# A change to a kernel

A Trainium2 kernel in raw Bass. Each change is traced through the code before it is run; then its result is given, and at the end why.

## The inputs

From the reference program:

~~~python
D_MODEL = 2048
BATCH = 1
SEQ = 256
DEPTH = 1
CHUNK = 64
N_META = 16
CONV_WIDTH = D_MODEL // 2
CONV_GROUPS = 8
CONV_KERNEL = 31
HEAD_DIM = 128
N_DELTA_HEADS = (D_MODEL // 2) // HEAD_DIM
DELTA_WIDTH = N_DELTA_HEADS * HEAD_DIM
SHORT_CONV = 4
MIX_WIDTH = CONV_WIDTH + DELTA_WIDTH
N_GROUPS = 4
EXPERTS_PER_GROUP = 8
N_EXPERTS = N_GROUPS * EXPERTS_PER_GROUP
TOP_K = 2
D_EXPERT = 512
EPS = 1e-6
IN_COLS = 2 * CONV_WIDTH + 4 * DELTA_WIDTH + 2 * N_DELTA_HEADS
kernel_name = 'hybrid_conformer_deltanet_hmoe'
_drawn_inputs = setup_inputs
def setup_inputs(seed: int = 0) -> dict:
    key = jax.random.key(seed)
    ks = jax.random.split(key, 24)
    f32 = jnp.float32
    def nrm(k, shape, scale):
        return jax.random.normal(k, shape, f32) * scale
    dt = jnp.exp(jax.random.uniform(ks[9], (DEPTH, N_DELTA_HEADS), f32, math.log(1e-3), math.log(1e-1)))
    return {
        'x': nrm(ks[0], (BATCH, SEQ, D_MODEL), 1.0),
        'meta': nrm(ks[1], (N_META, D_MODEL), 1.0),
        'attn_norm': 1.0 + nrm(ks[2], (DEPTH, D_MODEL), 0.02),
        'w_in': nrm(ks[3], (DEPTH, D_MODEL, IN_COLS), D_MODEL ** -0.5),
        'conv_dw_w': nrm(ks[4], (DEPTH, CONV_KERNEL, CONV_WIDTH), CONV_KERNEL ** -0.5),
        'conv_dw_b': nrm(ks[5], (DEPTH, CONV_WIDTH), 0.02),
        'conv_ln_g': 1.0 + nrm(ks[6], (DEPTH, CONV_WIDTH), 0.02),
        'conv_ln_b': nrm(ks[7], (DEPTH, CONV_WIDTH), 0.02),
        'short_conv_w': nrm(ks[8], (DEPTH, SHORT_CONV, 3 * DELTA_WIDTH), SHORT_CONV ** -0.5),
        'a_log': jnp.log(jax.random.uniform(ks[10], (DEPTH, N_DELTA_HEADS), f32, 1.0, 16.0)),
        'dt_bias': dt + jnp.log(-jnp.expm1(-dt)),
        'delta_norm_g': 1.0 + nrm(ks[11], (DEPTH, HEAD_DIM), 0.02),
        'w_out': nrm(ks[12], (DEPTH, MIX_WIDTH, D_MODEL), MIX_WIDTH ** -0.5),
        'ffn_norm': 1.0 + nrm(ks[13], (DEPTH, D_MODEL), 0.02),
        'w_group': nrm(ks[14], (DEPTH, D_MODEL, N_GROUPS), D_MODEL ** -0.5),
        'b_group': nrm(ks[15], (DEPTH, N_GROUPS), 0.01),
        'w_router': nrm(ks[16], (DEPTH, D_MODEL, N_EXPERTS), D_MODEL ** -0.5),
        'b_router': nrm(ks[17], (DEPTH, N_EXPERTS), 0.01),
        'w_gate': nrm(ks[18], (DEPTH, N_EXPERTS, D_MODEL, D_EXPERT), D_MODEL ** -0.5),
        'w_up': nrm(ks[19], (DEPTH, N_EXPERTS, D_MODEL, D_EXPERT), D_MODEL ** -0.5),
        'w_down': nrm(ks[20], (DEPTH, N_EXPERTS, D_EXPERT, D_MODEL), D_EXPERT ** -0.5),
        'final_norm': 1.0 + nrm(ks[21], (D_MODEL,), 0.02),
    }
def setup_inputs(seed=0):
    import zlib
    import numpy as np
    out = dict(_drawn_inputs(seed))
    spreads = {}
    factors = {'attn_norm': 3.403,
     'conv_ln_g': 12.531,
     'conv_ln_b': 24.536,
     'delta_norm_g': 3.714,
     'ffn_norm': 2.875,
     'b_group': 177.141,
     'b_router': 5.294,
     'final_norm': 21.144,
     'conv_dw_b': 3.368}
    for name, (base, spread) in spreads.items():
        noise = np.random.default_rng([zlib.crc32(name.encode()), seed]).standard_normal(out[name].shape)
        drawn = base * np.exp(spread * noise) if base else spread * noise
        out[name] = jnp.asarray(drawn.astype(out[name].dtype))
    for name, factor in factors.items():
        out[name] = (out[name] * factor).astype(out[name].dtype)
    return out
~~~

## The kernel

This version passes the check below. Parts that the changes do not touch are left out, as marked.

~~~python
from contextlib import ExitStack
import concourse.bass as bass
import numpy as np
from concourse import mybir
F32 = mybir.dt.float32
I32 = mybir.dt.int32
U32 = mybir.dt.uint32
ALU = mybir.AluOpType
ACT = mybir.ActivationFunctionType
AX = mybir.AxisListType.X
P = 128
D = 2048
KD = D // P
META = 16
SEQ = 256
TT = SEQ // P
T = META + SEQ
HD = 128
NH = 8
CW = 1024
TAPS = 31
SHORT = 4
# ... lines 23 to 29 left out
EPS = 1e-6
# ... lines 31 to 35 left out
PAIRS = NE // 2
AS_FREED = 16
# ... lines 38 to 46 stand in the diff
    cst = np.zeros((P, C_END), np.float32)
    cst[:, C_ID:C_ID + P] = i == j
# ... lines 49 to 51 left out
    cst[:, C_ONE:C_ONE + P] = 1
    cst[:, C_I64:C_I64 + CAP] = np.arange(CAP)
# ... lines 54 to 59 stand in the diff
    return cst, masks.reshape(P, -1)
def n_levels(c):
    return 4 if c == 0 else 7
# ... lines 63 to 83 left out
JOIN = len(LEVELS) - 1
PE_AT, ACT_AT, DVE_AT, POOL_AT = (delta_counts(e) for e in ("pe", "act", "dve", "pool"))
# ... lines 86 to 104 left out
TILES = tile_order()
LAST_C = [max(n for n, tl in enumerate(TILES) if tl[0] == "c" and tl[1] % 8 // 4 == hh) for hh in range(2)]
LAST_V = [max(n for n, tl in enumerate(TILES) if tl[0] == "c" and tl[1] // 4 == 4 + hh) for hh in range(2)]
C_ORDER = [tl[1] for tl in TILES if tl[0] == "c"]
# ... lines 109 to 119 left out
    for c, hh in GROUPS:
        q = max(q, 4 * ((LAST_C[hh] + 1) if c else (LAST_V[hh] + 2)) + 2)
        for event in delta_events("pe", c):
# ... lines 123 to 142 left out
def hybrid_kernel(nc, x, meta, attn_norm, w_in, conv_dw_w, conv_dw_b, conv_ln_g, conv_ln_b, short_conv_w,
                  a_log, dt_bias, delta_norm_g, w_out, ffn_norm, w_group, b_group, w_router, b_router,
                  w_gate, w_up, w_down, final_norm, cst_in, masks_in, out):
    with ExitStack() as ctx:
# ... lines 147 to 154 left out
        region_s = sb("region_s", 1536)
        region_m = sb("region_m", 4096 + 4 * T + BANK)
        cst = sb("cst", C_END)
# ... lines 158 to 166 left out
        small = sb("small", 416)
        rounds_i = sb("rounds_i", 2, I32)
        idx_u = sb("idx_u", 32, U32)
        banks = [ctx.enter_context(nc.psum_tensor(f"bank{i}", [P, BANK], F32))[:, :] for i in range(8)]
        slot = [ring[:, SLOT * s:SLOT * (s + 1)] for s in range(SLOTS)]
        region_q, region_y = region_qy[:, 0:QKV * (T + 3)], region_qy[:, QKV * (T + 3):]
        gate_e, conv_acc = region_m[:, 4096:4096 + 2 * T], region_m[:, 4096 + 2 * T:4096 + 4 * T]
# ... lines 174 to 176 left out
        ident, upper, lower = cst[:, C_ID:C_ID + P], cst[:, C_UP:C_UP + P], cst[:, C_LOW:C_LOW + P]
        supper, ones = cst[:, C_SUP:C_SUP + P], cst[:, C_ONE:C_ONE + P]
        mask3 = masks[:, :].rearrange("p (l n) -> p l n", n=P)
        g_attn, g_ffn, g_delta = cols[:, 0:16], cols[:, 16:32], cols[:, 32:33]
# ... lines 181 to 186 left out
        raw = region_q.rearrange("p (c t) -> p c t", t=T + 3)
        glu = region_y.rearrange("p (c t) -> p c t", t=HISTORY + T)
        mixT = region_m[:, 0:4096].rearrange("p (c t) -> p c t", t=SEQ)
        def temp(n, base=region_h):
            return base[:, BANK * n:BANK * (n + 1)].rearrange("p (h n) -> p h n", h=4)
        k_tok, r_tok, scratch, decay, att, ug, x_inv, y_inv = (temp(n) for n in range(8))
        rhs_part = rows[:, :].rearrange("p (h n) -> p h n", h=4)
        state = region_s[:, 0:1024].rearrange("p (h n) -> p h n", h=8)
        lmask = [temp(2, region_s), lmask1.rearrange("p (h n) -> p h n", h=4)]
        w_tok = lmask[1]
        o_tok = ug
        h_res = region_h[:, :].rearrange("p (t n) -> p t n", t=TT)
        un = region_u[:, 0:4096].rearrange("p (t n) -> p t n", t=TT)
        uTf = [region_s[:, BANK * i:BANK * (i + 1)].rearrange("p (k t) -> p k t", k=4) for i in range(2)]
# ... lines 201 to 209 stand in the diff
        ypair = region_m[:, 2816:4864]
        hs = region_s[:, 0:FE // 2]
# ... lines 212 to 222 left out
        ba_tok = small[:, 8:56].rearrange("p (c n) -> p c n", c=3)
        beta = small[:, 56:80].rearrange("p (c n) -> p c n", c=3)
        gdec = small[:, 80:104].rearrange("p (c n) -> p c n", c=3)
# ... lines 226 to 228 left out
        egs = small[:, 160:232].rearrange("p (c n) -> p c n", c=3)
        kk, rk, qq, rq = (small[:, 232 + 4 * i:236 + 4 * i] for i in range(4))
        coef_s, coef_a, coef_b, coef_o = (small[:, 248 + 4 * i:252 + 4 * i] for i in range(4))
        oo, ro, rq2, lnt = (small[:, 264 + 4 * i:268 + 4 * i] for i in range(4))
        lnq = small[:, 280:284]
# ... lines 234 to 295 left out
        ba_copied = sem("ba_copied")
        ba_turned = sem("ba_turned")
        gate_act = sem("gate_act")
        gate_dve = sem("gate_dve")
        gsum_done = sem("gsum_done")
        gexp_ready = sem("gexp_ready")
# ... lines 302 to 308 left out
        delta_pe = sem("delta_pe")
        delta_act = sem("delta_act")
        delta_dve = sem("delta_dve")
        delta_pool = sem("delta_pool")
# ... lines 313 to 358 left out
            def then(self, ins):
                ins.then_inc(self.s, 1)
                self.n += 1
                return ins
            def settle(self):
                self.eng.wait_ge(self.s, self.base + self.n)
        def b4(ap, n=P):
            return ap.unsqueeze(2).to_broadcast([ap.shape[0], 4, n])
        def m4(ap):
            return ap.unsqueeze(1).to_broadcast([ap.shape[0], 4, ap.shape[1]])
        bk = [b_[:, :].rearrange("p (h n) -> p h n", h=4) for b_ in banks]
# ... lines 370 to 541 left out
        def _(pe):
# ... lines 543 to 574 left out
            def gate_products():
                pe.wait_ge(later_loaded, 16 * N_LATER)
                pe.wait_ge(zeroed, 4)
                for k in range(KD):
                    side = 32 * (k % 4)
                    last = mm(banks[4][side:side + 32, 0:T], w_ba[:, 16 * k:16 * k + 32], uT[:, k, :],
                              start=k < 4, stop=k >= KD - 4)
# ... lines 582 to 593 stand in the diff
                    last = mm(banks[6][:, o + 16:o + 24], ones[0:m, :], gdec[0:m, c, :], start=True, stop=True)
                last.then_inc(gsum_done, 1)
            def project(n, b, j, width):
                if n >= 2:
                    pe.wait_ge((tile_read0, tile_read1)[n % 2], n // 2)
                for g in range(4):
# ... lines 600 to 611 left out
                        last.then_inc(tile_done, 1)
# ... lines 613 to 620 stand in the diff
                    t0, m = CHUNKS[c]
                    heads = [(j, 4 * hh + j) for j in range(4)]
                    pe.wait_ge(silu_done, QKV // 2 * hh + (12 if c else 8))
                    q_, k_, v_ = (lambda h, o=o: raw[:, o + h, SHORT - 1 + t0:SHORT - 1 + t0 + m] for o in (0, 8, 16))
# ... lines 625 to 635 stand in the diff
                    pe.wait_ge(delta_dve, DVE_AT[(g, "turn")])
# ... lines 637 to 666 stand in the diff
                                for b_, lo in zip(A_BANKS, HALVES):
                                    last = mm(bk[b_][lo, j, lo], lmask[v % 2][lo, j, lo], y_inv[lo, j, lo],
                                              start=True, stop=True)
                        last.then_inc(delta_pe, 1)
                        yield
                        pe.wait_ge(delta_act, ACT_AT[(g, f"a{v}")])
# ... lines 673 to 684 stand in the diff
                                for b_, lo in zip(Y_BANKS, HALVES):
# ... lines 686 to 688 left out
                        last.then_inc(delta_pe, 1)
                        yield
                    pe.wait_ge(delta_dve, DVE_AT[(g, f"b{n_levels(c) - 1}")])
                    for j, h in heads:
                        last = mm(bk[7][0:m, j, :], y_inv[0:m, j, 0:m], r_tok[0:m, j, :], start=True, stop=True)
# ... lines 694 to 713 stand in the diff
                for quarter, _ in enumerate(project(n, b, j, SEQ if kind == "z" else T - unused(kind, ch))):
# ... lines 715 to 989 left out
        def _(act):
# ... lines 991 to 998 left out
            def ln_exp_table():
                use_table("natural_log_exp_and_others")
# ... lines 1001 to 1026 left out
            for i in UT_BY_ACT:
                t, g = i // 4, i % 4
                act.wait_ge(x_turned, 2 + i)
                for k in range(4):
                    last = act_fn(uT[:, 4 * g + k, META + P * t:META + P * (t + 1)], bk[2 + i % 5][:, k, :], ACT.Copy,
                                  scale=g_attn[:, 4 * g + k:4 * g + k + 1])
                last.then_inc(ut_act, 1)
            def take_raw(n, i):
# ... lines 1035 to 1037 left out
                skip = unused("c", C_ORDER[i])
                act_fn(raw[:, C_ORDER[i], SHORT - 1 + skip:], banks[n % 2][:, 0:T - skip], ACT.Copy).then_inc(
# ... lines 1040 to 1047 stand in the diff
                act.wait_ge(gate_dve, 2)
                act_fn(tb[:, :, :], ta[:, :, :], ACT.Exp, scale=-1.0).then_inc(gate_act, 1)
                act_fn(beta[:, :, :], ba_tok[:, :, 0:NH], ACT.Exp, scale=-1.0).then_inc(gate_act, 1)
                act.wait_ge(later_loaded, 16 * N_LATER)
                act_fn(ea, alog_b[:, :], ACT.Exp).then_inc(gate_act, 1)
                act.wait_ge(gate_act, 1)
                act_fn(ta[:, :, :], tb[:, :, :], ACT.Ln, bias=1.0).then_inc(gate_act, 1)
# ... lines 1055 to 1097 stand in the diff
                                last = act_fn(scratch[lo, :, lo], bk[b_][lo, :, lo], ACT.Copy)
                        last.then_inc(delta_act, 1)
                        yield
                        yield
# ... lines 1102 to 1116 stand in the diff
                if m >= 2:
                    act.wait_ge(gated, m - 1)
# ... lines 1119 to 1249 left out
        def _(dve):
            tt, ts, stt = dve.tensor_tensor, dve.tensor_scalar, dve.scalar_tensor_tensor
            own = Order(dve, order_dve)
            def step(ins):
                own.then(ins)
                own.settle()
# ... lines 1256 to 1291 left out
                dve.wait_ge(cols_ready, 2)
            def gates():
# ... lines 1294 to 1300 stand in the diff
                dve.wait_ge(gate_dve, 1)
                stt(out=ta[:, :, :], in0=tb[:, :, :], scalar=-1.0, in1=tb[:, :, :], op0=ALU.mult, op1=ALU.max)
                ts(gdec[:, :, :], tb[:, :, :], 0.0, None, ALU.max).then_inc(gate_dve, 1)
                dve.wait_ge(gate_act, 4)
                tt(gdec[:, :, :], gdec[:, :, :], ta[:, :, :], ALU.add).then_inc(gate_dve, 1)
                dve.wait_ge(gate_dve, 3)
                stt(out=gdec[:, :, :], in0=gdec[:, :, :], scalar=-1.0, in1=ea.unsqueeze(1).to_broadcast([P, 3, NH]),
                    op0=ALU.mult, op1=ALU.mult).then_inc(gate_dve, 1)
# ... lines 1309 to 1314 stand in the diff
                acc = conv_acc[:, T * (i % 2) + t0:T * (i % 2 + 1)]
# ... lines 1316 to 1319 left out
                for j in range(1, SHORT):
                    ins = stt(out=acc, in0=raw[:, ch, j + t0:j + T], scalar=short_w[:, j, ch:ch + 1], in1=acc,
                              op0=ALU.mult, op1=ALU.add)
                    if j < SHORT - 1:
# ... lines 1324 to 1374 stand in the diff
                                tt(x_inv[lo, :, lo], x_inv[lo, :, lo], bk[b_][lo, :, lo], ALU.subtract)
                            for b_, lo in zip(Y_BANKS, HALVES):
                                last = tt(y_inv[lo, :, lo], y_inv[lo, :, lo], bk[b_][lo, :, lo], ALU.subtract)
                        last.then_inc(delta_dve, 1)
# ... lines 1379 to 1412 stand in the diff
                        for j in (j0, j0 + 1):
# ... lines 1414 to 1417 left out
                            stt(out=acc, in0=glu[:, j, tap:tap + SEQ], scalar=dw_w[:, tap, j:j + 1],
                                in1=acc if tap else cols[:, 33 + j:34 + j].to_broadcast([P, SEQ]),
                                op0=ALU.mult, op1=ALU.add).then_inc(conv_tap, 1)
                yield 8
            n_gated = n_silu_z = 0
            back_done = set()
# ... lines 1424 to 1456 left out
            for n, (kind, j, _, _) in enumerate(TILES):
# ... lines 1458 to 1463 left out
                        some_taps(0 if event == "decay" else TAPS_BETWEEN if event else 2 * TAPS_BETWEEN)
# ... lines 1465 to 1469 left out
                elif kind in "az":
                    gate(n, kind, j, m_gate)
# ... lines 1472 to 1478 stand in the diff
                some_taps(TAPS_BETWEEN)
            some_taps(TAPS * 8)
            for i in range(4):
                pr = mixT[:, 2 * i:2 * i + 2, :]
                dve.wait_ge(ln_pe, i + 1)
                stt(out=pr, in0=banks[4 + i][:, :].rearrange("p (c n) -> p c n", c=2), scalar=-1.0 / P, in1=pr,
                    op0=ALU.mult, op1=ALU.add).then_inc(ln_dve, 1)
# ... lines 1486 to 1673 left out
        def _(pool):
            pool.memset(region_h[:, 0:P + BANK], 0.0).then_inc(warm_zeroed, 1)
            pool.memset(glu[:, :, 0:HISTORY], 0.0).then_inc(zeroed, 1)
            pool.memset(ba_tok[:, :, :], 0.0).then_inc(zeroed, 1)
# ... lines 1678 to 1680 left out
            pool.memset(raw[:, :, 0:SHORT - 1], 0.0).then_inc(zeroed, 1)
            def delta():
                for g in GROUPS:
                    c, hh = g
# ... lines 1685 to 1691 stand in the diff
                            pool.wait_ge(delta_dve, DVE_AT[(g, "att")])
                            args = (att[0:m], att[0:m], m4(upper[0:m, 0:m]))
                        elif event == "fade":
                            args = (state[:, hs4], state[:, hs4], b4(egs[:, c, 16 + 4 * hh:20 + 4 * hh]))
                        else:
                            v = int(event[4:])
                            if v == 0:
                                pool.wait_ge(delta_dve, DVE_AT[(g, "decay")])
                            elif v == 2:
                                pool.wait_ge(delta_dve, DVE_AT[(g, "lvl0")])
# ... lines 1702 to 1715 stand in the diff
            first_added = pool.value_load(rounds_i[0:1, 1:2], min_val=8 * PAIRS - 7, max_val=8 * PAIRS * (SEQ // CAP) - 7)
# ... lines 1717 to 1724 left out
def kernel(**inputs):
# ... lines 1726 to 1730 left out
    arrays, args = {}, []
    named = [(n, _np.ascontiguousarray(inputs[n])) for n in _INS]
    named += list(zip(("cst_in", "masks_in"), shape_constants()))
    for name, a in named:
        arrays[f"in_{name}_dram"] = a
        args.append(nc.dram_tensor(f"in_{name}_dram", a.shape, _mybir.dt.from_np(a.dtype), kind="ExternalInput").ap())
    args.append(nc.dram_tensor("out_0_dram", (1, SEQ, D), F32, kind="ExternalOutput").ap())
# ... lines 1738 to 1740 left out
~~~

## The check

Each version is built for the chip and then run in the instruction-level simulator with its race detector on. The run must end, and the outputs must be finite and agree with the reference within bounds. A version can fail by a data race, a semaphore race, a deadlock, NaN or inf, wrong values, a read of memory that it has not written, or a refusal by the build. The simulator fills memory that was never written with NaN and refuses most reads of bytes that still belong to an earlier tile. The race detector takes semaphore waits and drains, with what follows from them, as order. Queue order serves between TensorE's matmuls and transposes, except in the row-tile case below; on another engine it does not order a compute instruction's write after an earlier compute instruction's read, whatever the distance. It also counts as data races, when nothing orders them, two engines on one PSUM bank and 32-partition quadrant, reads included; two matmuls from different row tiles of one tiling mode into one bank and quadrant; and two Pool instructions in which different Q7 cores both read or both write the same 16 partitions, the cores being counted from each operand's start partition. A wait on an engine's compute instruction covers its earlier compute instructions. Most reads of SBUF or PSUM bytes last written under another tensor's name are refused, padding included.

## Change 1, to the kernel above

~~~diff
--- before.py
+++ after.py
@@ -38,9 +38,11 @@
 HISTORY = TAPS - 1 - META
 C_ID, C_UP, C_LOW, C_SUP, C_ONE, C_I64, C_I32, C_FOLD = 0, 128, 256, 384, 512, 640, 704, 736
 C_FOLD4 = 736 + 36
-C_END = C_FOLD4 + 16
+C_HEAD = C_FOLD4 + 16
+C_END = C_HEAD + 4
 LEVELS = [1, 2, 4, 8, 16, 32, 64]
 CHUNKS = [(0, META), (META, P), (META + P, P)]
+PK = 4 * META
 GROUPS = [(c, hh) for hh in range(2) for c in range(3)]
 def shape_constants():
     i, j = np.arange(P)[:, None], np.arange(P)[None, :]
@@ -54,6 +56,7 @@
     cst[:, C_I32:C_I32 + NE] = np.arange(NE)
     cst[:, C_FOLD:C_FOLD + 36] = i % CAP == np.arange(36)
     cst[:, C_FOLD4:C_FOLD4 + 16] = i % 32 == np.arange(16)
+    cst[:, C_HEAD:C_HEAD + 4] = i // META == np.arange(4)
     masks = np.zeros((P, len(LEVELS), P), np.float32)
     for n, b in enumerate(LEVELS):
         masks[:, n] = (i // (2 * b) == j // (2 * b)) & (i // b % 2 == 1) & (j // b % 2 == 0)
@@ -201,9 +204,14 @@
         w_slots = slot + [region_q[:, SLOT * i:SLOT * (i + 1)] for i in range(3)] + [region_y[:, 0:SLOT]]
         uTe = region_m[:, 768:2816].rearrange("p (k n) -> p k n", n=P)
         baT = region_s[:, 0:T]
+        kv0 = region_s[:, 512:512 + 2 * PK]
         lgT = rows[:, 0:SEQ]
         fold = cst[:, C_FOLD:C_FOLD + 36]
         fold4 = cst[:, C_FOLD4:C_FOLD4 + 16]
+        of_head = cst[0:PK, C_HEAD:C_HEAD + 4]
+        baT0 = region_s[:, T:T + PK]
+        g_pk, beta_pk = small[0:PK, 400:402], small[0:PK, 402:404]
+        head_part = small[0:PK, 404:412].rearrange("p (s j) -> p s j", s=2)
         logits_tok = [banks[2][:, SEQ + 36 * t:SEQ + 36 * (t + 1)] for t in range(TT)]
         ranks = banks[3][:, 0:3 * NE]
         ln_sq = [region_u[:, 2 * SEQ * i:2 * SEQ * (i + 1)].rearrange("p (c n) -> p c n", c=2) for i in range(4)]
@@ -582,12 +590,15 @@
                 last.then_inc(ba_done, 1)
             def gate_turns():
                 pe.wait_ge(ba_copied, 1)
-                for c, (t0, m) in enumerate(CHUNKS):
+                mm(banks[5][0:PK, 0:16], baT0, fold4, start=True, stop=True)
+                for c, (t0, m) in list(enumerate(CHUNKS))[1:]:
                     last = mm(banks[5][0:m, 16 * c:16 * (c + 1)], baT[:, t0:t0 + m], fold4, start=True, stop=True)
                 last.then_inc(ba_turned, 1)
             def decay_sums():
-                pe.wait_ge(gate_dve, 6)
-                for c, (t0, m) in enumerate(CHUNKS):
+                pe.wait_ge(gate_dve, 8)
+                for v in range(4):
+                    mm(banks[6][0:PK, 0:2], mask3[0:PK, v, 0:PK], g_pk, start=v == 0, stop=v == 3)
+                for c, (t0, m) in list(enumerate(CHUNKS))[1:]:
                     o = 24 * c
                     mm(banks[6][0:m, o:o + 8], upper[0:m, 0:m], gdec[0:m, c, :], start=True, stop=True)
                     mm(banks[6][0:m, o + 8:o + 16], lower[0:m, 0:m], gdec[0:m, c, :], start=True, stop=True)
@@ -613,8 +624,43 @@
                     elif j == 3:
                         last.then_inc(slot_free[s], 1)
                     yield
+            def delta_packed(g):
+                rows4 = slice(0, PK)
+                k4, v4 = kv0[:, 0:PK], kv0[:, PK:2 * PK]
+                tr(banks[2][rows4, 0:P], k4, ident)
+                tr(banks[3][rows4, 0:P], v4, ident)
+                mm(banks[5][rows4, 0:PK], k4, k4, start=True, stop=True).then_inc(delta_pe, 1)
+                yield
+                pe.wait_ge(delta_dve, DVE_AT[(g, "turn")])
+                pe.wait_ge(delta_act, ACT_AT[(g, "turn")])
+                mm(banks[6][rows4, 0:PK], ug[rows4, 0, 0:PK], lower[rows4, 0:PK], start=True, stop=True).then_inc(delta_pe, 1)
+                yield
+                pe.wait_ge(delta_pool, POOL_AT[(g, "mask0")])
+                tr(banks[3][rows4, 0:PK], lmask[0][rows4, 0, 0:PK], ident[rows4, 0:PK]).then_inc(delta_pe, 1)
+                yield
+                for v in range(1, n_levels(0)):
+                    pe.wait_ge(delta_pool, POOL_AT[(g, f"mask{v}")])
+                    pe.wait_ge(delta_dve, DVE_AT[(g, "lvl0" if v == 1 else f"b{v - 1}")])
+                    mm(banks[3][rows4, 0:PK], lmask[v % 2][rows4, 0, 0:PK], y_inv[rows4, 0, 0:PK],
+                       start=True, stop=True).then_inc(delta_pe, 1)
+                    yield
+                    pe.wait_ge(delta_act, ACT_AT[(g, f"a{v}")])
+                    if v == 1:
+                        pe.wait_ge(delta_dve, DVE_AT[(g, "rhs")])
+                    last = mm(banks[4][rows4, 0:PK], x_inv[rows4, 0, 0:PK], scratch[rows4, 0, 0:PK], start=True, stop=True)
+                    if v < n_levels(0) - 1:
+                        last = mm(banks[6][rows4, 0:PK], scratch[rows4, 0, 0:PK], x_inv[rows4, 0, 0:PK], start=True, stop=True)
+                    last.then_inc(delta_pe, 1)
+                    yield
+                pe.wait_ge(delta_dve, DVE_AT[(g, f"b{n_levels(0) - 1}")])
+                mm(banks[7][rows4, 0:P], y_inv[rows4, 0, 0:PK], r_tok[rows4, 0, :], start=True, stop=True).then_inc(delta_pe, 1)
+                yield
+                pe.wait_ge(delta_act, ACT_AT[(g, "solve")])
+                pe.wait_ge(delta_pool, POOL_AT[(g, "keys")])
+                mm(banks[6], k_tok[rows4, 0, :], w_tok[rows4], start=True, stop=True).then_inc(delta_pe, 1)
+                yield
             def delta():
-                pe.wait_ge(gexp_ready, 9)
+                pe.wait_ge(gexp_ready, 7)
                 prev = None
                 for g in GROUPS:
                     c, hh = g
@@ -625,11 +671,15 @@
                     if prev:
                         pe.wait_ge(delta_dve, DVE_AT[(prev, delta_events("dve", prev[0])[-1])])
                         pe.wait_ge(delta_act, ACT_AT[(prev, delta_events("act", prev[0])[-1])])
+                    if c == 0:
+                        for _ in delta_packed(g):
+                            yield
+                        prev = g
+                        continue
                     for j, h in heads:
                         tr(bk[2][0:m, j, :], k_(h), ident)
                         tr(bk[3][0:m, j, :], v_(h), ident)
-                        if c:
-                            tr(bk[4][0:m, j, :], q_(h), ident)
+                        tr(bk[4][0:m, j, :], q_(h), ident)
                         last = mm(bk[5][0:m, j, 0:m], k_(h), k_(h), start=True, stop=True)
                     last.then_inc(delta_pe, 1)
                     yield
@@ -637,30 +687,25 @@
                     pe.wait_ge(delta_act, ACT_AT[(g, "turn")])
                     for j, h in heads:
                         last = mm(bk[6][0:m, j, 0:m], ug[0:m, j, 0:m], lower[0:m, 0:m], start=True, stop=True)
-                    if c:
-                        mm(banks[7][0:m, :], lower[0:m, 0:m], ug[0:m, :, 0:m], start=True, stop=True)
-                        for j, h in heads:
-                            last = mm(bk[2][0:m, j, 0:m], k_(h), q_(h), start=True, stop=True)
+                    mm(banks[7][0:m, :], lower[0:m, 0:m], ug[0:m, :, 0:m], start=True, stop=True)
+                    for j, h in heads:
+                        last = mm(bk[2][0:m, j, 0:m], k_(h), q_(h), start=True, stop=True)
                     last.then_inc(delta_pe, 1)
                     yield
                     pe.wait_ge(delta_pool, POOL_AT[(g, "mask0")])
                     for j, h in heads:
                         last = tr(bk[3][0:m, j, 0:m], lmask[0][0:m, j, 0:m], ident[0:m, 0:m])
-                    if c:
-                        pe.wait_ge(delta_dve, DVE_AT[(g, "att")])
-                        for j, h in heads:
-                            mm(bk[5][:, j, :], k_(h), state[:, h, :], start=True, stop=True)
-                            last = mm(bk[2][:, j, :], q_(h), state[:, h, :], start=True, stop=True)
+                    pe.wait_ge(delta_dve, DVE_AT[(g, "att")])
+                    for j, h in heads:
+                        mm(bk[5][:, j, :], k_(h), state[:, h, :], start=True, stop=True)
+                        last = mm(bk[2][:, j, :], q_(h), state[:, h, :], start=True, stop=True)
                     last.then_inc(delta_pe, 1)
                     yield
                     for v in range(1, n_levels(c)):
                         pe.wait_ge(delta_pool, POOL_AT[(g, f"mask{v}")])
                         pe.wait_ge(delta_dve, DVE_AT[(g, "lvl0" if v == 1 else f"b{v - 1}")])
                         for j, h in heads:
-                            if c == 0:
-                                last = mm(bk[3][0:m, j, 0:m], lmask[v % 2][0:m, j, 0:m], y_inv[0:m, j, 0:m],
-                                          start=True, stop=True)
-                            elif v == JOIN:
+                            if v == JOIN:
                                 last = mm(bk[3][0:CAP, j, CAP:P], lmask[v % 2][CAP:P, j, 0:CAP], y_inv[CAP:P, j, CAP:P],
                                           start=True, stop=True)
                             else:
@@ -673,12 +718,7 @@
                         if v == 1:
                             pe.wait_ge(delta_dve, DVE_AT[(g, "rhs")])
                         for j, h in heads:
-                            if c == 0:
-                                last = mm(bk[4][0:m, j, 0:m], x_inv[0:m, j, 0:m], scratch[0:m, j, 0:m], start=True, stop=True)
-                                if v < n_levels(c) - 1:
-                                    last = mm(bk[6][0:m, j, 0:m], scratch[0:m, j, 0:m], x_inv[0:m, j, 0:m],
-                                              start=True, stop=True)
-                            elif v == JOIN:
+                            if v == JOIN:
                                 last = mm(bk[4][0:CAP, j, CAP:P], x_inv[0:CAP, j, 0:CAP], scratch[0:CAP, j, CAP:P],
                                           start=True, stop=True)
                             else:
@@ -694,20 +734,18 @@
                     last.then_inc(delta_pe, 1)
                     yield
                     pe.wait_ge(delta_act, ACT_AT[(g, "solve")])
-                    pe.wait_ge(delta_pool, POOL_AT[(g, "scores" if c else "keys")])
+                    pe.wait_ge(delta_pool, POOL_AT[(g, "scores")])
                     for j, h in heads:
                         if c < 2:
                             last = mm(bk[6][:, j, :], k_tok[0:m, j, :], w_tok[0:m, j, :], start=True, stop=True)
-                        if c:
-                            last = mm(bk[4][:, j, :], att[0:m, j, 0:m], w_tok[0:m, j, :], start=True, stop=True)
+                        last = mm(bk[4][:, j, :], att[0:m, j, 0:m], w_tok[0:m, j, :], start=True, stop=True)
                     last.then_inc(delta_pe, 1)
                     yield
-                    if c:
-                        pe.wait_ge(delta_dve, DVE_AT[(g, "scale")])
-                        for j, h in heads:
-                            last = tr(bk[3][:, j, :], o_tok[:, j, :], ident)
-                        last.then_inc(delta_pe, 1)
-                        yield
+                    pe.wait_ge(delta_dve, DVE_AT[(g, "scale")])
+                    for j, h in heads:
+                        last = tr(bk[3][:, j, :], o_tok[:, j, :], ident)
+                    last.then_inc(delta_pe, 1)
+                    yield
                     prev = g
             steps = delta()
             for n, (kind, ch, b, j) in enumerate(TILES):
@@ -1040,8 +1078,13 @@
                     (tile_read0, tile_read1)[n % 2], 1)
             def silu_raw(i):
                 act.wait_ge(short_done, i + 1)
-                t0 = META if C_ORDER[i] < NH else 0
-                act_fn(raw[:, C_ORDER[i], SHORT - 1 + t0:], conv_acc[:, T * (i % 2) + t0:T * (i % 2 + 1)], ACT.Silu
+                ch = C_ORDER[i]
+                if ch >= NH:
+                    if ch % NH >= 4:
+                        act.wait_ge(delta_pe, PE_AT[((0, 0), "turn")])
+                    to = PK * (ch // NH - 1) + META * (ch % 4)
+                    act_fn(kv0[:, to:to + META], conv_acc[:, T * (i % 2):T * (i % 2) + META], ACT.Silu)
+                act_fn(raw[:, ch, SHORT - 1 + META:], conv_acc[:, T * (i % 2) + META:T * (i % 2 + 1)], ACT.Silu
                        ).then_inc(silu_done, 1)
             def gate_logits():
                 ln_exp_table()
@@ -1055,43 +1098,68 @@
             def decays():
                 ln_exp_table()
                 act.wait_ge(gsum_done, 1)
-                for c, (_, m) in enumerate(CHUNKS):
+                act_fn(egs[0:PK, 0, 0:2], banks[6][0:PK, 0:2], ACT.Exp).then_inc(gexp_ready, 1)
+                for c, (_, m) in list(enumerate(CHUNKS))[1:]:
                     for at, n_ in ((0, m), (8, m), (16, P)):
                         act_fn(egs[0:n_, c, at:at + 8], banks[6][0:n_, 24 * c + at:24 * c + at + 8], ACT.Exp
                                ).then_inc(gexp_ready, 1)
+            def delta_packed(g):
+                rows4 = slice(0, PK)
+                act.wait_ge(delta_pe, PE_AT[(g, "turn")])
+                act_fn(k_tok[rows4, 0, :], banks[2][rows4, 0:P], ACT.Copy)
+                act_fn(r_tok[rows4, 0, :], banks[3][rows4, 0:P], ACT.Copy)
+                act_fn(scratch[rows4, 0, :], banks[2][rows4, 0:P], ACT.Square).then_inc(delta_act, 1)
+                yield
+                ln_exp_table()
+                act.wait_ge(delta_dve, DVE_AT[(g, "turn")])
+                own.then(act_fn(lnt[rows4, 0:1], kk[rows4, 0:1], ACT.Ln, bias=EPS))
+                own.settle()
+                own.then(act_fn(rk[rows4, 0:1], lnt[rows4, 0:1], ACT.Exp, scale=-0.5))
+                act.wait_ge(delta_pe, PE_AT[(g, "decay")])
+                act_fn(decay[rows4, 0, 0:PK], banks[6][rows4, 0:PK], ACT.Exp).then_inc(delta_act, 1)
+                yield
+                yield
+                for v in range(1, n_levels(0)):
+                    act.wait_ge(delta_pe, PE_AT[(g, f"a{v}")])
+                    act_fn(scratch[rows4, 0, 0:PK], banks[3][rows4, 0:PK], ACT.Copy).then_inc(delta_act, 1)
+                    yield
+                    yield
+                act.wait_ge(delta_pe, PE_AT[(g, "solve")])
+                for j in range(4):
+                    last = act_fn(w_tok[rows4, j, :], banks[7][rows4, 0:P], ACT.Copy, scale=of_head[:, j:j + 1])
+                last.then_inc(delta_act, 1)
+                yield
+                yield
             def delta():
                 for g in GROUPS:
                     c, hh = g
                     t0, m = CHUNKS[c]
+                    if c == 0:
+                        for _ in delta_packed(g):
+                            yield
+                        continue
                     act.wait_ge(delta_pe, PE_AT[(g, "turn")])
                     act_fn(k_tok[0:m], bk[2][0:m], ACT.Copy)
                     act_fn(r_tok[0:m], bk[3][0:m], ACT.Copy)
-                    last = act_fn(scratch[0:m], bk[2][0:m], ACT.Square)
-                    if c:
-                        last = act_fn(x_inv[0:m], bk[4][0:m], ACT.Square)
-                    last.then_inc(delta_act, 1)
+                    act_fn(scratch[0:m], bk[2][0:m], ACT.Square)
+                    act_fn(x_inv[0:m], bk[4][0:m], ACT.Square).then_inc(delta_act, 1)
                     yield
                     ln_exp_table()
                     act.wait_ge(delta_dve, DVE_AT[(g, "turn")])
                     own.then(act_fn(lnt[0:m], kk[0:m], ACT.Ln, bias=EPS))
-                    if c:
-                        own.then(act_fn(lnq[0:m], qq[0:m], ACT.Ln, bias=EPS))
+                    own.then(act_fn(lnq[0:m], qq[0:m], ACT.Ln, bias=EPS))
                     own.settle()
                     own.then(act_fn(rk[0:m], lnt[0:m], ACT.Exp, scale=-0.5))
-                    if c:
-                        own.then(act_fn(rq[0:m], lnq[0:m], ACT.Exp, scale=-0.5))
-                        own.then(act_fn(rq2[0:m], lnq[0:m], ACT.Exp, scale=-1.0))
+                    own.then(act_fn(rq[0:m], lnq[0:m], ACT.Exp, scale=-0.5))
+                    own.then(act_fn(rq2[0:m], lnq[0:m], ACT.Exp, scale=-1.0))
                     act.wait_ge(delta_pe, PE_AT[(g, "decay")])
                     act_fn(decay[0:m, :, 0:m], bk[6][0:m, :, 0:m], ACT.Exp).then_inc(delta_act, 1)
-                    if c:
-                        act_fn(att[0:m, :, 0:m], bk[7][0:m, :, 0:m], ACT.Exp).then_inc(delta_act, 1)
+                    act_fn(att[0:m, :, 0:m], bk[7][0:m, :, 0:m], ACT.Exp).then_inc(delta_act, 1)
                     yield
                     yield
                     for v in range(1, n_levels(c)):
                         act.wait_ge(delta_pe, PE_AT[(g, f"a{v}")])
-                        if c == 0:
-                            last = act_fn(scratch[0:m, :, 0:m], bk[3][0:m, :, 0:m], ACT.Copy)
-                        elif v == JOIN:
+                        if v == JOIN:
                             last = act_fn(scratch[0:CAP, :, CAP:P], bk[3][0:CAP, :, CAP:P], ACT.Copy)
                         else:
                             for b_, lo in zip(A_BANKS, HALVES):
@@ -1102,15 +1170,13 @@
                     act.wait_ge(delta_pe, PE_AT[(g, "solve")])
                     act_fn(w_tok[0:m], bk[7][0:m], ACT.Copy).then_inc(delta_act, 1)
                     yield
-                    if c:
-                        ln_exp_table()
-                        act.wait_ge(delta_dve, DVE_AT[(g, "apply")])
-                        own.then(act_fn(lnt[0:m], oo[0:m], ACT.Ln, bias=EPS))
-                        own.settle()
-                        act_fn(ro[0:m], lnt[0:m], ACT.Exp, scale=-0.5).then_inc(delta_act, 1)
-                    yield
-                    if c:
-                        yield
+                    ln_exp_table()
+                    act.wait_ge(delta_dve, DVE_AT[(g, "apply")])
+                    own.then(act_fn(lnt[0:m], oo[0:m], ACT.Ln, bias=EPS))
+                    own.settle()
+                    act_fn(ro[0:m], lnt[0:m], ACT.Exp, scale=-0.5).then_inc(delta_act, 1)
+                    yield
+                    yield
             def gate(n, kind, m):
                 use_table("silu_and_others" if kind == "z" else "sigmoid_and_others")
                 act.wait_ge(tile_done, n + 1)
@@ -1294,7 +1360,7 @@
                 dve.wait_ge(ba_turned, 1)
                 dve.wait_ge(zeroed, 5)
                 dve.wait_ge(later_loaded, 16 * N_LATER)
-                dve.tensor_copy(ba_tok[0:META, 0, :], banks[5][0:META, 0:16])
+                dve.tensor_copy(ba_tok[0:PK, 0, :], banks[5][0:PK, 0:16])
                 step(dve.tensor_copy(ba_tok[:, 1:3, :], banks[5][:, 16:48].rearrange("p (c n) -> p c n", c=2)))
                 dtb3 = dt_b[:, :].unsqueeze(1).to_broadcast([P, 3, NH])
                 tt(tb[:, :, :], ba_tok[:, :, NH:], dtb3, ALU.add).then_inc(gate_dve, 1)
@@ -1309,6 +1375,12 @@
                 ts(beta[:, :, :], beta[:, :, :], 1.0, None, ALU.add).then_inc(gate_dve, 1)
                 dve.wait_ge(gate_dve, 5)
                 dve.reciprocal(beta[:, :, :], beta[:, :, :]).then_inc(gate_dve, 1)
+                dve.wait_ge(gate_dve, 6)
+                for n, (one, all_) in enumerate(((g_pk, gdec), (beta_pk, beta))):
+                    step(tt(head_part, all_[0:PK, 0, :].rearrange("p (s j) -> p s j", s=2),
+                            of_head.unsqueeze(1).to_broadcast([PK, 2, 4]), ALU.mult))
+                    dve.tensor_reduce(one, head_part, AX, ALU.add).then_inc(gate_dve, 1)
+                    dve.wait_ge(gate_dve, 7 + n)
             def short_conv(n, i):
                 ch = C_ORDER[i]
                 t0 = META if ch < NH else 0
@@ -1324,51 +1396,75 @@
                         step(ins)
                     else:
                         ins.then_inc(short_done, 1)
+            def delta_packed(g):
+                hh, rows4 = g[1], slice(0, PK)
+                dve.wait_ge(delta_pe, PE_AT[(g, "turn")])
+                ts(ug[rows4, 0, 0:PK], upper[rows4, 0:PK], g_pk[:, hh:hh + 1], None, ALU.mult)
+                dve.wait_ge(delta_act, ACT_AT[(g, "turn")])
+                dve.tensor_reduce(kk[rows4, 0:1], scratch[rows4, 0, :], AX, ALU.add).then_inc(delta_dve, 1)
+                yield
+                dve.wait_ge(delta_act, ACT_AT[(g, "decay")])
+                own.then(tt(decay[rows4, 0, 0:PK], decay[rows4, 0, 0:PK], banks[5][rows4, 0:PK], ALU.mult))
+                step(tt(coef_b[rows4, 0:1], beta_pk[:, hh:hh + 1], rk[rows4, 0:1], ALU.mult))
+                step(tt(coef_s[rows4, 0:1], coef_b[rows4, 0:1], rk[rows4, 0:1], ALU.mult))
+                ts(decay[rows4, 0, 0:PK], decay[rows4, 0, 0:PK], coef_s[rows4, 0:1], None, ALU.mult).then_inc(delta_dve, 1)
+                yield
+                dve.wait_ge(delta_pe, PE_AT[(g, "lvl0")])
+                tt(y_inv[rows4, 0, 0:PK], ident[rows4, 0:PK], banks[3][rows4, 0:PK], ALU.subtract)
+                tt(x_inv[rows4, 0, 0:PK], ident[rows4, 0:PK], lmask[0][rows4, 0, 0:PK], ALU.subtract).then_inc(delta_dve, 1)
+                yield
+                ts(r_tok[rows4, 0, :], r_tok[rows4, 0, :], coef_b[rows4, 0:1], None, ALU.mult).then_inc(delta_dve, 1)
+                for v in range(1, n_levels(0)):
+                    yield
+                    dve.wait_ge(delta_pe, PE_AT[(g, f"b{v}")])
+                    if v < n_levels(0) - 1:
+                        tt(x_inv[rows4, 0, 0:PK], x_inv[rows4, 0, 0:PK], banks[6][rows4, 0:PK], ALU.subtract)
+                    tt(y_inv[rows4, 0, 0:PK], y_inv[rows4, 0, 0:PK], banks[4][rows4, 0:PK], ALU.subtract).then_inc(delta_dve, 1)
+                    yield
+                yield
+                dve.wait_ge(delta_pe, PE_AT[(g, "apply")])
+                dve.tensor_copy(state[:, 4 * hh:4 * hh + 4], bk[6]).then_inc(delta_dve, 1)
+                yield
             def delta():
-                dve.wait_ge(gexp_ready, 9)
+                dve.wait_ge(gexp_ready, 7)
                 for g in GROUPS:
                     c, hh = g
                     t0, m = CHUNKS[c]
                     hs4 = slice(4 * hh, 4 * hh + 4)
+                    if c == 0:
+                        for _ in delta_packed(g):
+                            yield
+                        continue
                     e_up = egs[0:m, c, hs4]
                     dve.wait_ge(delta_pe, PE_AT[(g, "turn")])
                     tt(ug[0:m, :, 0:m], m4(upper[0:m, 0:m]), b4(gdec[0:m, c, hs4], m), ALU.mult)
                     dve.wait_ge(delta_act, ACT_AT[(g, "turn")])
-                    last = dve.tensor_reduce(kk[0:m], scratch[0:m], AX, ALU.add)
-                    if c:
-                        last = dve.tensor_reduce(qq[0:m], x_inv[0:m], AX, ALU.add)
-                    last.then_inc(delta_dve, 1)
+                    dve.tensor_reduce(kk[0:m], scratch[0:m], AX, ALU.add)
+                    dve.tensor_reduce(qq[0:m], x_inv[0:m], AX, ALU.add).then_inc(delta_dve, 1)
                     yield
                     dve.wait_ge(delta_act, ACT_AT[(g, "decay")])
                     own.then(tt(decay[0:m, :, 0:m], decay[0:m, :, 0:m], bk[5][0:m, :, 0:m], ALU.mult))
                     own.then(tt(coef_b[0:m], beta[0:m, c, hs4], rk[0:m], ALU.mult))
-                    if c:
-                        tt(coef_a[0:m], e_up, rk[0:m], ALU.mult)
+                    tt(coef_a[0:m], e_up, rk[0:m], ALU.mult)
                     own.settle()
                     step(tt(coef_s[0:m], coef_b[0:m], rk[0:m], ALU.mult))
                     tt(decay[0:m, :, 0:m], decay[0:m, :, 0:m], b4(coef_s[0:m], m), ALU.mult).then_inc(delta_dve, 1)
-                    if c:
-                        dve.wait_ge(delta_act, ACT_AT[(g, "att")])
-                        tt(att[0:m, :, 0:m], att[0:m, :, 0:m], bk[2][0:m, :, 0:m], ALU.mult).then_inc(delta_dve, 1)
+                    dve.wait_ge(delta_act, ACT_AT[(g, "att")])
+                    tt(att[0:m, :, 0:m], att[0:m, :, 0:m], bk[2][0:m, :, 0:m], ALU.mult).then_inc(delta_dve, 1)
                     yield
                     dve.wait_ge(delta_pe, PE_AT[(g, "lvl0")])
                     tt(y_inv[0:m, :, 0:m], m4(ident[0:m, 0:m]), bk[3][0:m, :, 0:m], ALU.subtract)
                     tt(x_inv[0:m, :, 0:m], m4(ident[0:m, 0:m]), lmask[0][0:m, :, 0:m], ALU.subtract).then_inc(delta_dve, 1)
                     yield
-                    if c:
-                        step(tt(rhs_part[0:m], bk[5][0:m], b4(coef_a[0:m]), ALU.mult))
-                        own.then(tt(r_tok[0:m], r_tok[0:m], rhs_part[0:m], ALU.subtract))
-                        tt(o_tok[0:m], bk[2][0:m], b4(e_up), ALU.mult)
-                        own.settle()
+                    step(tt(rhs_part[0:m], bk[5][0:m], b4(coef_a[0:m]), ALU.mult))
+                    own.then(tt(r_tok[0:m], r_tok[0:m], rhs_part[0:m], ALU.subtract))
+                    tt(o_tok[0:m], bk[2][0:m], b4(e_up), ALU.mult)
+                    own.settle()
                     tt(r_tok[0:m], r_tok[0:m], b4(coef_b[0:m]), ALU.mult).then_inc(delta_dve, 1)
                     for v in range(1, n_levels(c)):
                         yield
                         dve.wait_ge(delta_pe, PE_AT[(g, f"b{v}")])
-                        if c == 0:
-                            if v < n_levels(c) - 1:
-                                tt(x_inv[0:m, :, 0:m], x_inv[0:m, :, 0:m], bk[6][0:m, :, 0:m], ALU.subtract)
-                            last = tt(y_inv[0:m, :, 0:m], y_inv[0:m, :, 0:m], bk[4][0:m, :, 0:m], ALU.subtract)
-                        elif v == JOIN:
+                        if v == JOIN:
                             last = tt(y_inv[0:CAP, :, CAP:P], y_inv[0:CAP, :, CAP:P], bk[4][0:CAP, :, CAP:P], ALU.subtract)
                         else:
                             for b_, lo in zip(X_BANKS, HALVES[:1 if v == JOIN - 1 else 2]):
@@ -1379,34 +1475,30 @@
                         yield
                     yield
                     dve.wait_ge(delta_pe, PE_AT[(g, "apply")])
-                    if c:
-                        step(tt(o_tok, o_tok, bk[4], ALU.add))
-                        step(tt(scratch, o_tok, o_tok, ALU.mult))
-                        step(dve.tensor_reduce(oo, scratch, AX, ALU.add))
-                        ins = stt(out=oo, in0=oo, scalar=1.0 / HD ** 2, in1=rq2, op0=ALU.mult, op1=ALU.mult)
-                        if c == 2:
-                            ins.then_inc(delta_dve, 1)
-                        else:
-                            dve.wait_ge(delta_pool, POOL_AT[(g, "fade")])
-                            tt(state[:, hs4], state[:, hs4], bk[6], ALU.add).then_inc(delta_dve, 1)
-                        dve.wait_ge(delta_act, ACT_AT[(g, "norm")])
-                        step(stt(out=coef_o, in0=ro, scalar=HD ** -0.5, in1=rq, op0=ALU.mult, op1=ALU.mult))
-                        tt(o_tok, o_tok, b4(coef_o), ALU.mult).then_inc(delta_dve, 1)
-                        yield
-                        dve.wait_ge(delta_pe, PE_AT[(g, "back")])
-                        n_z = min(max(n_silu_z - 4 * hh, 0), 4)
-                        z4 = mixT[:, 8 + 4 * hh:12 + 4 * hh, t0 - META:t0 - META + P]
-                        if n_z:
-                            last = stt(out=z4[:, 0:n_z], in0=bk[3][:, 0:n_z], scalar=g_delta, in1=z4[:, 0:n_z],
-                                       op0=ALU.mult, op1=ALU.mult)
-                        if n_z < 4:
-                            last = ts(z4[:, n_z:], bk[3][:, n_z:], g_delta, None, ALU.mult)
-                        last.then_inc(delta_dve, 1)
-                        back_done.add(g)
-                        yield
+                    step(tt(o_tok, o_tok, bk[4], ALU.add))
+                    step(tt(scratch, o_tok, o_tok, ALU.mult))
+                    step(dve.tensor_reduce(oo, scratch, AX, ALU.add))
+                    ins = stt(out=oo, in0=oo, scalar=1.0 / HD ** 2, in1=rq2, op0=ALU.mult, op1=ALU.mult)
+                    if c == 2:
+                        ins.then_inc(delta_dve, 1)
                     else:
-                        dve.tensor_copy(state[:, hs4], bk[6]).then_inc(delta_dve, 1)
-                        yield
+                        dve.wait_ge(delta_pool, POOL_AT[(g, "fade")])
+                        tt(state[:, hs4], state[:, hs4], bk[6], ALU.add).then_inc(delta_dve, 1)
+                    dve.wait_ge(delta_act, ACT_AT[(g, "norm")])
+                    step(stt(out=coef_o, in0=ro, scalar=HD ** -0.5, in1=rq, op0=ALU.mult, op1=ALU.mult))
+                    tt(o_tok, o_tok, b4(coef_o), ALU.mult).then_inc(delta_dve, 1)
+                    yield
+                    dve.wait_ge(delta_pe, PE_AT[(g, "back")])
+                    n_z = min(max(n_silu_z - 4 * hh, 0), 4)
+                    z4 = mixT[:, 8 + 4 * hh:12 + 4 * hh, t0 - META:t0 - META + P]
+                    if n_z:
+                        last = stt(out=z4[:, 0:n_z], in0=bk[3][:, 0:n_z], scalar=g_delta, in1=z4[:, 0:n_z],
+                                   op0=ALU.mult, op1=ALU.mult)
+                    if n_z < 4:
+                        last = ts(z4[:, n_z:], bk[3][:, n_z:], g_delta, None, ALU.mult)
+                    last.then_inc(delta_dve, 1)
+                    back_done.add(g)
+                    yield
             def conv():
                 for j0 in range(0, 8, 2):
                     for tap in range(TAPS):
@@ -1472,7 +1564,9 @@
                     m_gate += 1
                 if n == 10:
                     dve.wait_ge(ba_done, 1)
-                    dve.tensor_copy(baT, banks[4][:, 0:T]).then_inc(ba_copied, 1)
+                    dve.tensor_copy(baT, banks[4][:, 0:T])
+                    dve.tensor_copy(baT0.rearrange("p (j t) -> p j t", j=4),
+                                    banks[4][:, 0:META].unsqueeze(1).to_broadcast([P, 4, META])).then_inc(ba_copied, 1)
                 if n == 11:
                     gates()
             for _ in steps:
@@ -1685,7 +1779,10 @@
                     m = CHUNKS[c][1]
                     hs4 = slice(4 * hh, 4 * hh + 4)
                     for event in delta_events("pool", c):
-                        if event == "keys":
+                        if event == "keys" and c == 0:
+                            pool.wait_ge(delta_act, ACT_AT[(g, "turn")])
+                            args = (k_tok[0:PK, 0, :], k_tok[0:PK, 0, :], egs[0:PK, 0, hh:hh + 1].to_broadcast([PK, P]))
+                        elif event == "keys":
                             pool.wait_ge(delta_act, ACT_AT[(g, "turn")])
                             args = (k_tok[0:m], k_tok[0:m], b4(egs[0:m, c, 8 + 4 * hh:12 + 4 * hh]))
                         elif event == "scores":
@@ -1702,14 +1799,16 @@
                                 pool.wait_ge(delta_pe, PE_AT[(g, "lvl0")])
                             elif v > 2:
                                 pool.wait_ge(delta_pe, PE_AT[(g, f"a{v - 2}")])
-                            if v == JOIN:
+                            if c == 0:
+                                args = (lmask[v % 2][0:PK, 0, 0:PK], decay[0:PK, 0, 0:PK], mask3[0:PK, v, 0:PK])
+                            elif v == JOIN:
                                 args = (lmask[v % 2][0:m, :, 0:CAP], decay[0:m, :, 0:CAP], m4(mask3[0:m, v, 0:CAP]))
                             else:
                                 args = (lmask[v % 2][0:m, :, 0:m], decay[0:m, :, 0:m], m4(mask3[0:m, v, 0:m]))
                         pool.tensor_tensor(*args, ALU.mult).then_inc(delta_pool, 1)
                         yield
             pool.wait_ge(later_loaded, 16 * N_LATER)
-            pool.wait_ge(gexp_ready, 9)
+            pool.wait_ge(gexp_ready, 7)
             for _ in delta():
                 pass
             read_rounds(pool)
~~~

### Trace

1. The diff, hunk by hunk.
 - Constants: `C_HEAD` = 788, `C_END` = 792, `PK` = 64, and a one-hot head column block in `cst`.
 - Views: `kv0` = region_s[512:640], `baT0` = region_s[272:336], `g_pk`/`beta_pk`/`head_part` = small[400:412].
 - PE: `gate_turns`, `decay_sums`, new `delta_packed`, wait counts 9→7 and 6→8, `if c` branches folded.
 - ACT: `silu_raw`, `decays`, `delta_packed`, and the folded `delta`.
 - DVE: `gates`, `delta_packed`, the folded `delta`, and a second copy at n == 10.
 - Pool: packed `keys` and packed masks, count 9→7.

2. region_s aliasing. `state` is region_s[0:1024], so `kv0` lies in head 4 and `baT0` in head 2. Can a state write destroy them early? Group (0,0) writes only heads 0-3 (columns 0:512). Its copy follows gate_turns' read of `baT0` through ba_turned, the gates and gexp_ready. Heads 4-7 are first written by group (0,1) in `dve.tensor_copy(state[:, 4 * hh:4 * hh + 4], bk[6])`, after `PE_AT[(g, "apply")]`. PE's reads of `kv0` in that group's turn come before that. hh=0 groups use `state[:, h, :]` with h 0-3 only. `lmask[0]` starts at 1024. Uses of region_s before the first silu are not printed.

3. `kv0` fill. k channel 8: to = 0; 11: 48; v channel 16: 64; 19: 64+48 = 112, ending at 128. hh=1 channels 12 and 20 map to 0 and 64 again. Is that overwrite ordered after PE's reads? `act.wait_ge(delta_pe, PE_AT[((0, 0), "turn")])` precedes it, and the turn increment sits on the last matmul, after both transposes. RAW: PE waits `silu_done` 8 or 20, and the increment is on the second activation, which covers the first.

4. Can that new ACT wait hang? PE's turn of (0,0) needs silu_done 8 and gexp_ready 7. The 8/12 counts per half imply k and v of half 0, then q, then half 1. The schedule puts the turn at `LAST_V[hh] + 2`, two tiles after the last half-0 v, while four q tiles precede the first half-1 k. ACT reaches silu_raw(12) later than that. `decays` must run on ACT first; its call site is left out. In the passing code PE already blocks on gexp_ready at the turn, so ACT has to reach decays without PE passing that tile. No cycle shows.

5. Raw meta columns of k and v now stay unactivated. Who reads them? Groups c ≥ 1 read from `SHORT - 1 + t0` with t0 ≥ 16, and activation covers `SHORT - 1 + META:` onward. Nobody does.

6. Gate counts. tb 1, gdec max 2, add 3, mult 4, beta add 5, reciprocal 6, then reductions 7 and 8. `dve.wait_ge(gate_dve, 6)` orders the reads; `step` settles `head_part` before the reduction; the wait for 7 orders its rewrite. PE waits 8. ACT emits 1 + 2·3 = 7 gexp_ready increments, which equals the new waits.

7. Gate values. `baT0` repeats the 16 meta columns four times, so bank 5 row 16j+t has token t. `of_head` keeps head 4s + p//16 and the reduction gives [64,2]. Shapes agree. `of_head` is in cst; DVE comes after ba_turned, and PE used fold4 from cst before that. cst's load instructions are not printed.

8. `decay_sums`: four masks as lhsT, start at v 0, accumulating into banks[6][0:64, 0:2]. Masks b = 1,2,4,8 cover each pair i > j within a 16-block once, so row j gets the sum over later tokens of its own head, as `lower` gave. Does the next `start=True` at columns 24 destroy it? The PSUM page of the Trainium skill says first_mm clears bits, not data, and this group is finished. All row tiles start at partition 0.

9. Are other egs entries of chunk 0 still read? `keys` reads column hh; `e_up` is now only for c ≥ 1. Nothing unwritten is read.

10. Packed turn and decay. Bank 2 and 3 rows 0:64, bank 5 [64,64]. ACT reads 2 and 3 after the turn; DVE writes ug in SBUF and waits ACT's Square before reducing. Decay matmul gives sums over j < k ≤ i, including cross-head pairs; those are finite, with exp at most 1 since g is negative, and the masks zero them. DVE: `own.then` on decay, then two `step` settles, so the last in-place `ts` sees finished data. rk precedes ACT's decay increment.

11. Level loop. Pool mask0 waits DVE decay; PE transposes lmask[0]; DVE subtracts. mask2 rewrites lmask[0] after `lvl0` of DVE and PE; mask3 rewrites lmask[1] after a1. v=1: PE waits mask1 and lvl0, writes bank 3; ACT copies to scratch; PE waits a1 and rhs, writes banks 4 and 6; DVE subtracts after b1. v=2 waits b1, the same way. v=3 omits bank 6 and x_inv. Could ACT overwrite scratch while PE's b2 reads it? Its wait on a3 covers PE's earlier b2. The first scratch rewrite follows DVE's kk reduction via ACT's wait on DVE turn.

12. Solve and apply. Bank 7 [64,128]; ACT writes four scaled copies into w_tok, which is lmask[1]. Its last reader was a3, before PE solve. `scale=of_head[:, j:j + 1]` is a per-partition [64,1] operand, legal. Apply has K=64, M=128, N=512: one full bank. The one-hot leaves head j's rows only, so each state block is right. Bank 6's last DVE reader was b2, covered by b3.

13. Pool `keys`: [64,128] operands from partition 0, SBUF only; PE waits it before apply. Masks also start at partition 0, so the same cores own the same rows.

14. Yields. PE: turn, decay, lvl0, a/b pairs, solve, apply, as before for c = 0. ACT ends with two yields after solve as before; DVE's count agrees too. The folded c > 0 branches keep their order and increments.

15. small[400:412] fits in 416. Whether a left-out view covers those columns while they live cannot be seen.

16. Weighing: no printed line leads to a failure. The riskiest new access is the half-1 rewrite of `kv0`, closed by ACT's wait on `PE_AT[((0, 0), "turn")]`. The remaining doubt is hidden aliases in small or region_s and the placement of decays. The forecast is a pass.

Verdict before the run: it passes the check (chance of passing: 82 in 100).

### Result

The version passed the check. It also gave the right result on a Trainium2 chip.

## Why change 1 passed

A near version deadlocked:

~~~text
DeadlockException: Deadlock detected!
simulate(): machine quiescent with 33 timeline(s) still parked — deadlock:
  core 0 I-132: parked on SemWait { wait: SyncWait { sync_type: semaphore, id: 112, ant_name: Some("slot_free0"), wait_mode: sem_ge_imm, wait_value: Some(3), wait_reg: None }, receive_overhead_ns: 0 }
  core 0 I-1368: parked on SemWait { wait: SyncWait { sync_type: semaphore, id: 180, ant_name: Some("delta_dve"), wait_mode: sem_ge_imm, wait_value: Some(21), wait_reg: None }, receive_overhead_ns: 29 }
[cut]
~~~

From that version to this one:

~~~diff
--- before.py
+++ after.py
@@ -1482,18 +1482,22 @@
                     if c == 2:
                         ins.then_inc(delta_dve, 1)
-                        dve.wait_ge(delta_pe, PE_AT[(g, "back")])
-                        n_z = min(max(n_silu_z - 4 * hh, 0), 4)
-                        z4 = mixT[:, 8 + 4 * hh:12 + 4 * hh, t0 - META:t0 - META + P]
-                        if n_z:
-                            last = stt(out=z4[:, 0:n_z], in0=bk[3][:, 0:n_z], scalar=g_delta, in1=z4[:, 0:n_z],
-                                       op0=ALU.mult, op1=ALU.mult)
-                        if n_z < 4:
-                            last = ts(z4[:, n_z:], bk[3][:, n_z:], g_delta, None, ALU.mult)
-                        last.then_inc(delta_dve, 1)
-                        back_done.add(g)
-                        yield
                     else:
-                        dve.tensor_copy(state[:, hs4], bk[6]).then_inc(delta_dve, 1)
-                        yield
+                        dve.wait_ge(delta_pool, POOL_AT[(g, "fade")])
+                        tt(state[:, hs4], state[:, hs4], bk[6], ALU.add).then_inc(delta_dve, 1)
+                    dve.wait_ge(delta_act, ACT_AT[(g, "norm")])
+                    step(stt(out=coef_o, in0=ro, scalar=HD ** -0.5, in1=rq, op0=ALU.mult, op1=ALU.mult))
+                    tt(o_tok, o_tok, b4(coef_o), ALU.mult).then_inc(delta_dve, 1)
+                    yield
+                    dve.wait_ge(delta_pe, PE_AT[(g, "back")])
+                    n_z = min(max(n_silu_z - 4 * hh, 0), 4)
+                    z4 = mixT[:, 8 + 4 * hh:12 + 4 * hh, t0 - META:t0 - META + P]
+                    if n_z:
+                        last = stt(out=z4[:, 0:n_z], in0=bk[3][:, 0:n_z], scalar=g_delta, in1=z4[:, 0:n_z],
+                                   op0=ALU.mult, op1=ALU.mult)
+                    if n_z < 4:
+                        last = ts(z4[:, n_z:], bk[3][:, n_z:], g_delta, None, ALU.mult)
+                    last.then_inc(delta_dve, 1)
+                    back_done.add(g)
+                    yield
             def conv():
                 for j0 in range(0, 8, 2):
~~~

The change unnests the old `if c:` bodies and sends chunk 0 to `delta_packed`. The place most easily broken is the tail of DVE's `delta`, because PE's program for a later chunk still waits there: `pe.wait_ge(delta_dve, DVE_AT[(g, "scale")])`.

The passing tail keeps it right. After the state update of c = 1, or the counted `oo` instruction of c = 2, come the wait for ACT's "norm", the `coef_o` step, and `tt(o_tok, o_tok, b4(coef_o), ALU.mult).then_inc(delta_dve, 1)`, all for c = 1 and c = 2.

The near version lacks these lines. For c = 1 its tail after the `oo` instruction is only `dve.tensor_copy(state[:, hs4], bk[6]).then_inc(delta_dve, 1)`. Counted from the code, group (0, 0) gives 8 increments. Group (1, 0) brings "turn" to 9, "decay" 10, "att" 11, "lvl0" 12, "rhs" 13, six levels 14 to 19, the state update 20, "scale" 21. The message shows a wait for `delta_dve` at 21, and the only printed wait with that count is PE's "scale" wait of group (1, 0). DVE stops at 20: it goes on to the next group's PE "turn", which PE cannot issue. The `slot_free0` wait is likely downstream.

The deciding rule comes from the code: every increment counted in `DVE_AT` must be issued without waiting on PE work that itself waits for it.

The trace in hindsight. The forecast was right. Step 14 decided it: the folded branches "keep their order and increments", and a recount gives 21 for "scale" of group (1, 0). The step asserted this without counting the 14 increments of a later chunk, and step 16 ranked the `kv0` rewrite riskiest instead. Step 4 rested on a left-out tile order and call site of `decays`; step 15 on left-out views of `small`; step 2 on unprinted early uses of region_s. The simulator pass settles these for the simulator, and the correct chip result agrees.

To carry over. When a conditional body is unnested because one case moves to its own routine, recount each engine's increments for the remaining cases against the waits on them, and check that none now sits behind a wait that needs it.
